# A change to a kernel

A Trainium2 kernel in raw Bass. Each change is traced through the code before it is run; then its result is given, and at the end why.

## The inputs

From the reference program:

~~~python
D_MODEL = 1024
BATCH = 1
SEQ = 256
DEPTH = 2
N_MIXERS = 2
N_SB_LAYERS = (DEPTH + 1) // 2
N_MLA_LAYERS = DEPTH // 2
Q_BLOCK = 128
EPS = 1e-6
SB_HEADS = 16
SB_HEAD_DIM = D_MODEL // SB_HEADS
MLA_HEADS = 16
MLA_Q_LORA = 256
MLA_KV_LORA = 128
MLA_NOPE_DIM = 64
MLA_ROPE_DIM = 32
MLA_V_DIM = 64
ROPE_THETA = 10000.0
D_FF = 2816
FFN_RESIDUAL_WEIGHT = 0.5
N_NORMS_PER_LAYER = 6
N_A_LAYERS = DEPTH // 2
N_B_LAYERS = DEPTH - N_A_LAYERS
M_HEADS = 4
M_DV = D_MODEL // M_HEADS
M_DK = M_DV // 2
M_CHUNK = 64
GATE_CAP = 15.0
M_QK_W = M_HEADS * M_DK
M_V_W = M_HEADS * M_DV
M_IN_COLS = 2 * M_QK_W + 2 * M_V_W + 2 * M_HEADS
M_SPLITS = [M_QK_W, 2 * M_QK_W, 2 * M_QK_W + M_V_W, 2 * M_QK_W + 2 * M_V_W, 2 * M_QK_W + 2 * M_V_W + M_HEADS]
A_HEAD_DIM = 64
A_Q_HEADS = D_MODEL // A_HEAD_DIM
A_KV_HEADS = 4
A_GROUP = A_Q_HEADS // A_KV_HEADS
WINDOW = 128
ROPE_DIM = A_HEAD_DIM // 4
ROPE_THETA_2 = 500000.0
D_FF_2 = 4 * D_MODEL
PLE_DIM = 256
LN_EPS = 1e-5
def setup_inputs(seed=0):
    out = dict(first_inputs(seed))
    for name, value in second_inputs(seed + 1).items():
        if name != "x":
            out[name + "_2"] = value
    return out
def setup_inputs(seed=0):
    import zlib
    import numpy as np
    out = dict(_drawn_inputs(seed))
    spreads = {}
    factors = {'a_b_igate_2': 64.0,
     'a_head_norm_g_2': 36.907,
     'kv_b_2': 8.0,
     'b_b_q_2': 50.167,
     'b_sinks_2': 8.0,
     'b_b_o_2': 4.262,
     'ple_b_gate_2': 8.0}
    for name, (base, spread) in spreads.items():
        noise = np.random.default_rng([zlib.crc32(name.encode()), seed]).standard_normal(out[name].shape)
        drawn = base * np.exp(spread * noise) if base else spread * noise
        out[name] = __import__('jax').numpy.asarray(drawn.astype(out[name].dtype))
    for name, factor in factors.items():
        out[name] = (out[name] * factor).astype(out[name].dtype)
    return out
~~~

## The kernel

This version passes the check below. Parts that the changes do not touch are left out, as marked.

~~~python
from contextlib import ExitStack
import numpy as np
import concourse.bass as bass
from concourse import mybir
F32 = mybir.dt.float32
F32R = mybir.dt.float32r
I32 = mybir.dt.int32
ALU = mybir.AluOpType
ACT = mybir.ActivationFunctionType
AX = mybir.AxisListType
P = 128
S = 256
T = S // P
D = 1024
KD = D // P
BANK = 512
RAW = 2
RING = 4
UNIT = 2048
# ... lines 20 to 26 left out
HEADS = 16
HD = 64
PAIRS = HEADS // 2
QB = 3 * P
# ... lines 31 to 36 left out
M_HEADS = 4
M_DK = 128
M_DV = 256
# ... lines 40 to 49 left out
class Chain:
# ... lines 51 to 56 left out
    def count(self, ins):
        self.n += 1
        ins.then_inc(self.sem, 1)
def inverse_frequencies(theta, width):
    return (np.float32(theta) ** (-(np.arange(0, width, 2, dtype=np.float32) / np.float32(width)))).astype(np.float32)
def build(nc, a, out):
    ctx = ExitStack()
    with ctx:
# ... lines 65 to 69 left out
        xn = sb("scratch_rows", [P, T, D])
        xT = sb("turned_halves", [P, 2, KD, S], F32R)
        xTh, xTl = xT[:, 0], xT[:, 1]
        raw = sb("weights_raw", [P, RAW, UNIT])
        whi = sb("weights_high", [P, RING, UNIT], F32R)
        wlo = sb("weights_low", [P, RING, UNIT], F32R)
# ... lines 76 to 85 left out
        with nc.sbuf_tensor("work_front", [P, 9216], F32), nc.sbuf_tensor("softplus_halves", [P, 2, 4, QB], F32R) as halves, \
                nc.sbuf_tensor("exact_masks", [P, 4, P], F32R) as sb_masks:
            sb_high, sb_low = halves[:, 0], halves[:, 1]
        work = sb("work", [P, 13312])
        probs_T = sb("probs_turned", [P, 2, QB])
        neg_tri = sb("minus_lower", [P, P])
        neg_ones = sb("minus_ones", [P, P])
# ... lines 93 to 103 left out
        att_stat = sb("attention_stat", [P, 5, 2 * HEADS])
# ... lines 105 to 107 left out
        acc = ctx.enter_context(nc.psum_tensor("acc", [P, T, D], F32))
        wk = ctx.enter_context(nc.psum_tensor("wk", [P, 4, BANK], F32))
# ... lines 110 to 115 left out
        unit_done = sem("unit_done")
# ... lines 117 to 126 left out
        var_ready = sem("variance_ready")
        dev_ready = sem("deviation_ready")
# ... lines 129 to 186 left out
        plan, at = [], 0
# ... lines 188 to 210 left out
        def slot(tensor, u, k):
            return ring(tensor, u).rearrange("p (k n) -> p k n", k=k)
        NARROW = {}
        for name, U, _ in plan:
# ... lines 215 to 237 left out
        def column_half(c):
            return slice(c * BANK, (c + 1) * BANK)
# ... lines 240 to 247 left out
        sb_q = work[:, 0:2048].rearrange("p (j s) -> p j s", s=S)
        sb_k = work[:, 2048:4096].rearrange("p (j s) -> p j s", s=S)
        sb_v = work[:, 4096:6144].rearrange("p (t d) -> p t d", t=T)
        sb_a = work[:, 6144:6144 + 4 * QB].rearrange("p (b n) -> p b n", b=4)
        sb_e = work[:, 7680:7680 + 4 * QB].rearrange("p (b n) -> p b n", b=4)
        mla_q = work[:, 0:3072].rearrange("p (t h w) -> p t h w", t=T, h=HEADS)
        mla_qT = work[0:MLA_W, 3072:7168].rearrange("p (h s) -> p h s", s=S)
        mla_kT = work[0:MLA_W, 7168:11264].rearrange("p (h s) -> p h s", s=S)
        mla_v = work[:, 11264:13312].rearrange("p (t d) -> p t d", t=T)
        swa_q = work[:, 0:2048].rearrange("p (t h w) -> p t h w", t=T, h=HEADS)
        swa_kv = work[:, 2048:3072].rearrange("p (t n) -> p t n", t=T)
        swa_qT = work[:, 3072:5120].rearrange("p (j s) -> p j s", s=S)
        swa_kT = work[:, 7168:7680].rearrange("p (a s) -> p a s", s=S)
        swa_pairs = swa_q.rearrange("p t (j e) w -> p t j (e w)", e=2)
        hid_flat = hid.rearrange("p b n -> p (b n)")
        def head(name, n):
            return 8 * (n // 8) + 4 * (n % 2) + n % 8 // 2 if name == "swa" else n
        def raised(name, h):
# ... lines 266 to 279 stand in the diff
        ml_inv, ml_var, ml_half, ml_rs, ml_scale = [
            ml_small[:, c:c + 8] for c in (112, 120, 128, 136, 144)]
# ... lines 282 to 294 stand in the diff
        cos2 = trig[:, 80:96].rearrange("p (t n) -> p t n", t=T)
        NMAX, SUMS, RECIP, SINKX, SMALL = range(5)
        ATT = ("rows_kept_v", "roped", "fill_ready", "fill_a", "fill_v", "v_kept", "scores_ready",
               "max_ready", "probs_ready", "probs_turned", "probs_kept", "out_ready", "sum_read")
        mla_s = {n: sem("mla_" + n) for n in ATT + ("in_ready", "q_rows", "v_first", "k_copied", "squares", "c_scaled", "c_read",
                                                    "c_rows", "cq_turned", "k_kept", "ckv_turned", "cq_high", "ckv_high", "cq_kept",
                                                    "ckv_kept")}
        swa_s = {n: sem("swa_" + n) for n in ATT + ("scores_read", "roped_v", "sink_exp")}
        p_loaded = sem("ple_rows_loaded")
        ple_s = {n: sem("ple_" + n) for n in ("turned", "high", "kept", "biased", "gate", "projected", "half_projected", "times")}
        half_ready = sem("last_half_ready")
        whole = work[:, 12288:12800]
        ple_rows = work[:, 12800:13312].rearrange("p (t n) -> p t n", t=T)
        def sb_out(j, r=slice(0, S)):
            if j < 6:
                return hTh[:, j // 2, j % 2, r], hTl[:, j // 2, j % 2, r]
            return xTh[:, j, r], xTl[:, j, r]
        def sb_rows(n):
            return wk[:, n, :] if n < 2 else acc[:, n % 2, BANK:D]
        def rope(E, order, rows, sin, cos, n, at, tiles=range(T)):
# ... lines 315 to 317 left out
            prods = [work[:, at + j * size:at + (j + 1) * size]
                     .rearrange("p (t h n) -> p t h n", t=T, h=heads) for j in range(4)]
            x1, x2 = rows[:, :, :, 0:n], rows[:, :, :, n:2 * n]
            for t in tiles:
                c = cos[:, t, :].unsqueeze(1).broadcast_to([P, heads, n])
                s_ = sin[:, t, :].unsqueeze(1).broadcast_to([P, heads, n])
                for dst, src, by in ((0, x1, c), (1, x2, s_), (2, x2, c), (3, x1, s_)):
                    last = E.tensor_tensor(prods[dst][:, t], src[:, t], by, ALU.mult)
                    if not (t == tiles[-1] and dst == 3):
                        order.count(last)
            order.link(last)
            for t in tiles:
                last = E.tensor_tensor(x1[:, t], prods[0][:, t], prods[1][:, t], ALU.subtract)
                order.count(last)
                last = E.tensor_tensor(x2[:, t], prods[2][:, t], prods[3][:, t], ALU.add)
# ... lines 333 to 341 left out
        def _(sp):
            opened = []
            def load(u, src, k, n):
# ... lines 345 to 350 left out
                if raw_at[u] == RAW:
                    for name, at, _ in plan:
                        if name in ("sb", "mla", "mlstm") and (raw_before[u] or 0) < at < u:
                            sp.wait_ge(*((sbs["out_ready"], HEADS) if name == "sb" else (mixed, MIXED_AT[name] + 2 * T)))
                sp.dma_start(slot(raw, u, k)[:, :, 0:n], src).then_inc(landed[raw_at[u]], 16)
# ... lines 356 to 438 left out
            sp.dma_start(out_d[:, 1, BANK:D], x[:, 1, BANK:D]).then_inc(out_stored, 16)
            sp.wait_ge(out_stored, 48)
        @block.gpsimd
        def _(pool):
# ... lines 443 to 452 left out
            nc.gpsimd.memset(neg_ones[:, :], -1.0).then_inc(pool_chain, 1)
# ... lines 454 to 459 left out
            for col, theta, width in ((0, 10000.0, ROPE), (16, 500000.0, ROPE2)):
                for j, f in enumerate(inverse_frequencies(theta, width)):
                    ins = nc.gpsimd.memset(inv_freq[:, col + j:col + j + 1], float(f))
                    ins.then_inc(freq_ready, 1)
# ... lines 464 to 473 left out
            for j, b in enumerate(("a_b_igate_2", "a_b_fgate_2")):
                pool.dma_start(gate_bias[j * M_HEADS:(j + 1) * M_HEADS, 0:1],
                               a[b][0].rearrange("(h o) -> h o", o=1)).then_inc(ml["bias_loaded"], 16)
            pool.dma_start(sinks[:, :], a["b_sinks_2"][0].partition_broadcast(P)).then_inc(sinks_loaded, 16)
            def mla_stage():
                pool.wait_ge(trig_ready, 1)
                pool.wait_ge(mla_s["ckv_kept"], 4)
                pool.dma_start(mla_kT[NOPE:MLA_W, 1:HEADS, :],
                               mla_kT[NOPE:MLA_W, 0:1, :].broadcast_to([ROPE, HEADS - 1, S])).then_inc(mla_s["k_copied"], 16)
            def mlstm_stage(s, nv):
                if s:
# ... lines 485 to 490 stand in the diff
                sel = ml_select.rearrange("p (h n) -> p h n", n=P)
                nc.gpsimd.affine_select(out=sel, in_=sel, compare_op=ALU.not_equal, fill=-1.0, base=0,
                                        pattern=[[-1, M_HEADS], [0, P]], channel_multiplier=1).then_inc(ml["consts"], 1)
                pool.wait_ge(vec_loaded[nv % 3], 16 * (nv // 3 + 1))
                for t in range(T):
                    pool.wait_ge(ml["o_kept"], t + 1)
                    nc.gpsimd.tensor_tensor(ml_gate[:, t, :], ml_gate[:, t, :], vec[:, nv % 3, :],
                                            ALU.mult).then_inc(ml["gated"], 1)
            def swa_stage():
# ... lines 500 to 531 left out
        def _(pe):
            def wait_unit(u):
                pe.wait_ge(unit_ready, u + 1)
            def product(dst, left, right, first, last):
                (lh, ll), (rh, rl) = left, right
                nc.tensor.matmul(dst, lh, rh, start=first, stop=False)
                nc.tensor.matmul(dst, lh, rl, start=False, stop=False)
                return nc.tensor.matmul(dst, ll, rh, start=False, stop=last)
            fresh, mix_fresh = [None] * T, [None]
            def turn_half(name, c):
                for t in range(T):
                    pe.wait_ge(mixed, MIXED_AT[name] + T * c + t + 1)
                    for k in range(4 * c, 4 * c + 4):
                        at = (k % 2) * S + t * P
# ... lines 546 to 571 left out
            def pair_rows(dst, b, t, weights, k0):
                r = slice(t * P, (t + 1) * P)
                wait_turned(b, t, turned_high)
                for k in (2 * b, 2 * b + 1):
                    wh, wl = weights(k - k0)
# ... lines 577 to 584 left out
            def half_up(u, h, bank):
                wh, wl = slot(whi, u, 8), slot(wlo, u, 8)
# ... lines 587 to 591 left out
            def group_up(u, bank):
                wait_unit(u)
                half_up(u, 0, bank)
                half_up(u, 1, bank).then_inc(unit_done, 1)
            def joined_half(u, h, bank):
                wh, wl = slot(whi, u, 8), slot(wlo, u, 8)
# ... lines 598 to 610 left out
            def high_rows(dst, t, weights, pairs, k0):
                r = slice(t * P, (t + 1) * P)
                for b in pairs:
                    wait_turned(b, t, turned_high)
                    for k in (2 * b, 2 * b + 1):
                        wh, wl = weights(k - k0)
# ... lines 617 to 626 left out
            def group_piece(u, j, apart):
                wh, wl = slot(whi, u + j, 8), slot(wlo, u + j, 8)
                return (lambda t: acc[:, t, j * apart:j * apart + GW]), (lambda k: (wh[:, k, :], wl[:, k, :])), range(KD // 2), 0
            def tile_piece(u, j, dst, n):
                wh, wl = slot(whi, u + j, 4), slot(wlo, u + j, 4)
# ... lines 632 to 661 left out
            def open_joint(u, turn_second):
                both = slice(u % RING, u % RING + 2)
                wh = whi[:, both, :].rearrange("p u (k n) -> p k u n", k=8)
                wl = wlo[:, both, :].rearrange("p u (k n) -> p k u n", k=8)
# ... lines 666 to 681 left out
            def down_tile(u, b, t, first, last):
                wh, wl = slot(whi, u, 2), slot(wlo, u, 2)
# ... lines 684 to 709 left out
            def row_tile(u, dst, k0, t, n):
                wh, wl = slot(whi, u, 4), slot(wlo, u, 4)
                for b in (k0 // 2, k0 // 2 + 1):
                    mm = pair_rows(dst, b, t, lambda k: (wh[:, k, 0:n], wl[:, k, 0:n]), k0)
# ... lines 714 to 728 left out
                                mm.then_inc(result, 1)
                    else:
                        for h in range(2):
                            wait_unit(u + h)
                            for t in range(T):
                                mm = row_tile(u + h, dst(t, c), 4 * h, t, n)
                            mm.then_inc(unit_done, 1)
            def out_product(U, name, o):
                mix_fresh[0] = o
# ... lines 738 to 744 stand in the diff
                            mm.then_inc(unit_done, 1)
                        if (c, t) == ((1, 0) if name == "mlstm" else (0, 1)):
                            turn_half(name, 1)
                for t in range(T):
                    for c in range(2):
                        if t == 0:
                            wait_unit(U + 2 + c)
                        mm = row_tile(U + 2 + c, acc[:, t, c * BANK:(c + 1) * BANK], 4, t, BANK)
                        if t == T - 1:
# ... lines 754 to 758 left out
            def ffn(U, H, turn_second, between):
# ... lines 760 to 771 left out
                for r in range(2, FG):
# ... lines 773 to 779 left out
                    else:
                        group_up(up, 2)
# ... lines 782 to 812 left out
            def sb_stage(U, turn_second):
                row_product(U, lambda t, c: acc[:, t, c * BANK:(c + 1) * BANK], turn_second=turn_second)
                def group(n, half):
                    if half == 0:
                        wait_unit(U + 4 + n)
                        if n >= 4:
                            pe.wait_ge(sbs["k_kept" if n % 2 else "q_kept"], n // 2)
                    wh, wl = slot(whi, U + 4 + n, 8), slot(wlo, U + 4 + n, 8)
# ... lines 821 to 826 left out
                def out_tile(u, c, k0, t):
                    wait_unit(u)
                    wh, wl = slot(whi, u, 4), slot(wlo, u, 4)
# ... lines 830 to 833 left out
                def scores(p):
                    pe.wait_ge(sbs["q_kept"], p // 2 + 1)
                    pe.wait_ge(sbs["k_kept"], p // 2 + 1)
                    if p >= 2:
                        pe.wait_ge(sbs["weights_ready"], 2 * p - 2)
# ... lines 839 to 858 left out
                def values(p):
                    pe.wait_ge(sbs["weights_ready"], 2 * p + 2)
# ... lines 861 to 866 left out
                    for o, w, at in heads:
                        nc.tensor.matmul(o[:, P:S], sb_v[:, 1, at:at + HD], w[:, S:QB], start=False, stop=True,
                                         skip_group_check=True).then_inc(sbs["out_ready"], 1)
# ... lines 870 to 874 left out
                pe.wait_ge(sbs["v_kept"], 1)
# ... lines 876 to 936 left out
                    nc.tensor.matmul(acc[:, 1, c], p[:, S:QB], v(h, 1), start=False, stop=True).then_inc(sm["out_ready"], 1)
# ... lines 938 to 958 left out
            def mla_stage(U, turn_second):
# ... lines 960 to 974 left out
                def q_tile(u, t, dsts):
                    wait_unit(u)
                    wh, wl = slot(whi, u, 2), slot(wlo, u, 2)
# ... lines 978 to 1023 left out
                wh, wl = whi[:, u % RING, :], wlo[:, u % RING, :]
                for j in range(PAIRS):
# ... lines 1026 to 1028 left out
                    if f >= 6:
                        pe.wait_ge(mla_s["k_kept"], f - 5)
# ... lines 1031 to 1035 left out
                def v_tile(t):
                    wh, wl = slot(whi, u, HEADS), slot(wlo, u, HEADS)
# ... lines 1038 to 1045 left out
                def q_bank_free(f):
                    if f < 14:
                        pe.wait_ge(mla_s["k_kept"], f - 5)
# ... lines 1049 to 1054 left out
                def scores(h):
# ... lines 1056 to 1065 left out
                    nc.tensor.matmul(s[:, P:QB], q[:, P:S], k, start=True, stop=True).then_inc(mla_s["scores_ready"], 1)
# ... lines 1067 to 1079 left out
            def mlstm_stage(U, turn_second, o):
# ... lines 1081 to 1083 left out
                wh, wl = slot(whi, u, 8), slot(wlo, u, 8)
                for k in range(KD):
                    mm = product(wk[0:8, 0, 0:S], (wh[:, k, 0:8], wl[:, k, 0:8]), (xTh[:, k, :], xTl[:, k, :]), k == 0, k == KD - 1)
                mm.then_inc(unit_done, 1)
                group_up(U + 5, 1)
                group_up(U + 6, 2)
                pe.wait_ge(ml["gates_ready"], 1)
                for j, rows in enumerate((ML_PRE, ML_FORGET)):
                    mm = nc.tensor.matmul(wk[0:M_HEADS, 3, j * S:(j + 1) * S], ident[0:8, j * M_HEADS:(j + 1) * M_HEADS], rows,
# ... lines 1093 to 1099 stand in the diff
                for j, rows in enumerate((ML_G, ML_FLOOR)):
                    for t in range(T):
# ... lines 1102 to 1114 stand in the diff
                    nc.tensor.matmul(z[:, S:QB], k[:, P:S], q[:, P:S], start=True, stop=True).then_inc(ml["scores_ready"], 1)
# ... lines 1116 to 1133 stand in the diff
                for h in range(M_HEADS):
                    scores(h)
                v_unit(1)
                v_unit(2)
                pe.wait_ge(ml["v_kept"], 1)
                outputs(0)
                outputs(1)
                v_unit(3)
                turn_half("mlstm", 0)
                pe.wait_ge(ml["v_kept"], 2)
                outputs(2)
                outputs(3)
            def swa_stage(U, turn_second):
                pe.wait_ge(ple_s["times"], 1)
                row_product(U, lambda t, c: acc[:, t, BANK:D], halves=1, turn_second=turn_second, by_unit=True)
                row_product(U + 2, lambda t, c: acc[:, t, 0:BANK], halves=1)
                pe.wait_ge(swa_s["rows_kept_v"], 1)
                def second_half(h, t):
                    return row_tile(U + 4 + h, acc[:, t, BANK:D], 4 * h, t, BANK)
# ... lines 1153 to 1169 left out
                def scores(p):
# ... lines 1171 to 1178 left out
                    for s, q, kk in heads:
                        nc.tensor.matmul(s[:, P:QB], q[:, P:S], kk, start=True, stop=True,
                                         skip_group_check=True).then_inc(swa_s["scores_ready"], 1)
                def turn_late():
                    pe.wait_ge(swa_s["roped"], 2)
                    for b in range(2):
                        for e in range(2):
                            for t in range(T):
                                at = BANK + e * S + t * P
# ... lines 1188 to 1190 left out
            def ple_stage(U, n, turn_second):
# ... lines 1192 to 1194 left out
                wh, wl = slot(whi, u, 2), slot(wlo, u, 2)
# ... lines 1196 to 1252 left out
        def _(act):
            chain = Chain(act, act_chain)
            A = nc.scalar.activation
            next_unit, sums, first_sums, halves = [0], [0], [0], [0]
            def split(u):
# ... lines 1258 to 1260 left out
                A(part(whi, u), part(raw, u), ACT.Copy).then_inc(high_ready, 1)
# ... lines 1262 to 1265 left out
            def root_mean_square(src, t, at, half=False):
                sums[0] += 1
                A(xn[:, t, :], src, ACT.Square, accum_out=stat[:, at:at + 1]).then_inc(squared, 1)
                act.wait_ge(squared, sums[0])
                A(stat[:, at + 2:at + 3], stat[:, at:at + 1], ACT.Sqrt, scale=(4.0 if half else 1.0) / D,
                  bias=eps[:, 1:2] if half else eps[:, 0:1]).then_inc(std_ready, 1)
            def square_halves(t, src, waits, at, scale):
                for c in range(2):
                    act.wait_ge(*waits[c])
                    if c == 0:
                        A(xn[:, t, column_half(c)], src[:, column_half(c)], ACT.Square,
                          accum_out=stat[:, 34 + at:35 + at]).then_inc(half_squared, 1)
                    else:
                        sums[0] += 1
                        A(xn[:, t, column_half(c)], src[:, column_half(c)], ACT.Square, accum_out=stat[:, at:at + 1]).then_inc(squared, 1)
# ... lines 1281 to 1283 left out
                A(stat[:, at + 2:at + 3], stat[:, at:at + 1], ACT.Sqrt, scale=scale / D,
                  bias=stat[:, 40 + at:41 + at]).then_inc(std_ready, 1)
            def keep_turned(m, gain, t, pairs=range(KD // 2)):
                r = slice(t * P, (t + 1) * P)
                for b in pairs:
# ... lines 1289 to 1292 left out
                    else:
                        for k in (2 * b, 2 * b + 1):
                            ins = A(xTh[:, k, r], wk[:, b, t * S + (k % 2) * P:t * S + (k % 2 + 1) * P], ACT.Copy,
# ... lines 1296 to 1473 left out
            def attention(name, o, sm, sink):
# ... lines 1475 to 1481 left out
                for h in range(HEADS):
                    act.wait_ge(sm["max_ready"], h + 1)
                    for t, c in ((0, slice(0, P)), (1, slice(P, QB))):
                        e, at = raised(name, h)[:, c], 2 * head(name, h) + t
                        ins = A(e, e, ACT.Exp, bias=att_stat[:, NMAX, at:at + 1], accum_out=att_stat[:, SUMS, at:at + 1])
# ... lines 1487 to 1499 left out
            def mla_stage(U, o):
# ... lines 1501 to 1509 left out
                def keep_cq(t):
                    act.wait_ge(mla_s["cq_turned"], t + 1)
                    for k in range(2):
                        ins = A(xTh[:, k, t * P:(t + 1) * P], wk[:, 0, k * S + t * P:k * S + (t + 1) * P], ACT.Copy,
# ... lines 1514 to 1635 left out
        def _(dve):
# ... lines 1637 to 1646 left out
            def split_half(u, c):
# ... lines 1648 to 1650 left out
                ins = V.tensor_tensor(ring(wlo, u)[:, k], ring(raw, u)[:, k], ring(whi, u)[:, k].bitcast(F32), ALU.subtract)
# ... lines 1652 to 1654 left out
            def keep_turned(m, gain, t, pairs=range(KD // 2)):
                r = slice(t * P, (t + 1) * P)
                for b in pairs:
# ... lines 1658 to 1661 left out
                    else:
                        for k in (2 * b, 2 * b + 1):
                            ins = V.scalar_tensor_tensor(xTl[:, k, r], wk[:, b, t * S + (k % 2) * P:t * S + (k % 2 + 1) * P],
# ... lines 1665 to 1677 left out
            def scale_rows(t):
# ... lines 1679 to 1681 left out
                if t == 0:
                    ins = V.tensor_scalar(scales[:, :], ident[:, :], y, None, ALU.mult)
                else:
                    ins = V.tensor_scalar(xn[:, t, :], x[:, t, :], y, None, ALU.mult)
# ... lines 1686 to 1827 left out
            def sb_stage(U):
# ... lines 1829 to 1850 left out
                for m, mask in enumerate((neg_tri, neg_ones, ident, later)):
                    ins = V.tensor_copy(sb_masks[:, m, :], mask[:, :])
# ... lines 1853 to 1855 left out
                for t in range(T):
                    ins = V.tensor_copy(sb_v[:, t, :], acc[:, t, :])
# ... lines 1858 to 1885 left out
            def attention(name, o, U, sm, scale, bias, sink, after_two):
                def maxima(h):
                    dve.wait_ge(sm["scores_ready"], h + 1)
# ... lines 1889 to 1894 left out
                    V.tensor_reduce(both[:, 1:2], e[:, P:QB], AX.X, ALU.max, negate=True).then_inc(sm["max_ready"], 1)
                def pair_maxima(p):
                    dve.wait_ge(sm["scores_ready"], 2 * p + 2)
                    if p >= 2:
                        dve.wait_ge(sm["probs_turned"], 2 * p - 2)
                    at = (2 * p) % 4 * QB
                    e = hid_flat[:, at:at + 2 * QB].rearrange("p (e n) -> p e n", e=2)
                    V.scalar_tensor_tensor(e, wk[:, 0:2, 0:QB], scale, bias[:, :].unsqueeze(1).broadcast_to([P, 2, QB]),
                                           ALU.mult, ALU.add).then_inc(sm["scores_read"], 2)
# ... lines 1904 to 1916 left out
                def outputs(c):
                    dve.wait_ge(sm["out_ready"], 8 * c + 8)
# ... lines 1919 to 1924 left out
                    for t in range(T):
                        ins = V.tensor_tensor(xn[:, t, c * BANK:(c + 1) * BANK].rearrange("p (h w) -> p h w", w=HD),
                                              acc[:, t, c * BANK:(c + 1) * BANK].rearrange("p (h w) -> p h w", w=HD),
                                              r[:, :, t:t + 1].broadcast_to([P, 8, HD]), ALU.mult)
                        ins.then_inc(mixed, 1)
                for h in range(HEADS):
# ... lines 1931 to 1938 left out
                    if sink and h == 7:
                        dve.wait_ge(sm["fill_ready"], 5)
                        V.tensor_copy(swa_qT[:, 6:8, :], acc[:, 1, BANK:D].rearrange("p (e s) -> p e s", e=2)).then_inc(sm["fill_v"], 1)
# ... lines 1942 to 1948 left out
            def mla_stage(U, outs):
                k_rows = xn[:, :, 3 * P + NOPE:3 * P + MLA_W]
                def scale_cq(t):
                    dve.wait_ge(mla_s["squares"], 2 * t + 2)
                    chain.link(V.reciprocal(stat[:, 28 + 2 * t:30 + 2 * t], stat[:, 20 + 2 * t:22 + 2 * t]))
                    V.tensor_scalar(xn[:, t, 0:Q_LORA], acc[:, t, 0:Q_LORA], stat[:, 28 + 2 * t:29 + 2 * t],
                                    None, ALU.mult).then_inc(mla_s["c_scaled"], 1)
                def read_ckv(t):
                    chain.count(V.memset(xn[:, t, 3 * P:3 * P + NOPE], 0.0))
                    chain.count(V.tensor_copy(k_rows[:, t], acc[:, t, 3 * P:MLA_IN]))
                    V.tensor_scalar(xn[:, t, Q_LORA:3 * P], acc[:, t, Q_LORA:3 * P], stat[:, 29 + 2 * t:30 + 2 * t],
                                    None, ALU.mult).then_inc(mla_s["c_read"], 1)
# ... lines 1961 to 1964 left out
                def lows_cq(t):
                    r = slice(t * P, (t + 1) * P)
                    dve.wait_ge(mla_s["cq_high"], t + 1)
                    for k in range(2):
                        V.scalar_tensor_tensor(xTl[:, k, r], wk[:, 0, k * S + t * P:k * S + (t + 1) * P],
                                               gain_cols[:, 96 + k:97 + k], xTh[:, k, r].bitcast(F32),
                                               ALU.mult, ALU.subtract).then_inc(mla_s["cq_kept"], 1)
                def lows_ckv(t):
                    r = slice(t * P, (t + 1) * P)
                    dve.wait_ge(mla_s["ckv_high"], t + 1)
                    V.scalar_tensor_tensor(xTl[:, 2, r], wk[:, 1, r], gain_cols[:, 98:99], xTh[:, 2, r].bitcast(F32),
                                           ALU.mult, ALU.subtract).then_inc(mla_s["ckv_kept"], 1)
# ... lines 1977 to 1990 left out
                V.tensor_copy(work[:, 1536 + D:1536 + D + BANK], wk[:, 3, :]).then_inc(mla_s["fill_v"], 1)
                V.tensor_copy(work[:, 1536:1536 + D], acc[:, 1, :]).then_inc(mla_s["rows_kept_v"], 1)
# ... lines 1993 to 1997 left out
                def keep_v():
                    dve.wait_ge(unit_done, U + 5)
                    V.tensor_copy(mla_v[:, 1, :], acc[:, 1, :]).then_inc(mla_s["v_kept"], 1)
# ... lines 2001 to 2003 left out
            def mlstm_stage(U, outs):
# ... lines 2005 to 2009 left out
                chain.link(V.tensor_scalar(ML_PRE, ML_PRE, GATE_CAP, None, ALU.mult))
                V.tensor_scalar(ML_LOG.bitcast(I32), ML_PRE.bitcast(I32), 0x7fffffff, None,
                                ALU.bitwise_and).then_inc(ml["abs"], 1)
                split_to(U + 7)
                dve.wait_ge(ml["log"], 1)
                V.scalar_tensor_tensor(ML_FORGET, ML_PRE, 0.0, ML_LOG, ALU.min, ALU.subtract).then_inc(ml["gates_ready"], 1)
                chain.link(V.memset(ML_ONES, 1.0))
                split_to(U + 8)
                dve.wait_ge(ml["gates_turned"], 1)
                chain.link(V.tensor_tensor_scan(ML_F, ML_ONES, wk[0:M_HEADS, 3, S:2 * S], 0.0, ALU.mult, ALU.add))
                chain.link(V.tensor_tensor(ML_G, wk[0:M_HEADS, 3, 0:S], ML_F, ALU.subtract))
                chain.link(V.tensor_tensor_scan(ML_M, ML_G, ML_G, 0.0, ALU.max, ALU.max))
                V.tensor_tensor(ML_FLOOR, ML_F, ML_M, ALU.add).then_inc(ml["m_ready"], 1)
                split_to(U + 9)
                dve.wait_ge(ml["cols_turned"], 1)
                V.tensor_copy(ml_small[:, 32:48], wk[:, 3, 0:16]).then_inc(ml["cols_kept"], 1)
                dve.wait_ge(ml["cols_kept"], 1)
                for h in range(M_HEADS):
                    dve.wait_ge(ml["spread"], h // 2 + 1)
                    minus_m = wk[:, 1 + h // 2, (h % 2) * S:(h % 2 + 1) * S]
                    e = ml_decay[:, h, :]
                    V.scalar_tensor_tensor(e[:, 0:S], minus_m, ml_cols[:, 0, 0, h:h + 1], ml_bound[:, 0:S], ALU.add, ALU.min)
                    V.scalar_tensor_tensor(e[:, S:QB], minus_m[:, P:S], ml_cols[:, 0, 1, h:h + 1], ml_bound[:, S:QB],
                                           ALU.add, ALU.min).then_inc(ml["bounded"], 1)
# ... lines 2034 to 2056 stand in the diff
                    chain.link(V.reciprocal(den, den))
                    var = ml_var[:, 4 * p:4 * p + 4].rearrange("p (h t) -> p h t", t=T)
                    chain.link(V.tensor_tensor(var, ml_moments[:, 2 * p:2 * p + 2, :, 1], den, ALU.mult))
                    V.tensor_tensor(var, var, den, ALU.mult).then_inc(ml["var_ready"], 1)
# ... lines 2061 to 2068 stand in the diff
                    chain.link(V.tensor_tensor(ml_scale[:, n], ml_rs[:, n], ml_inv[:, n], ALU.mult))
                    for t in range(T):
                        for h in (2 * p, 2 * p + 1):
                            c, j = slice(h * M_DV, (h + 1) * M_DV), T * h + t
                            ins = V.tensor_scalar(xn[:, t, c], xn[:, t, c], ml_scale[:, j:j + 1], None, ALU.mult)
                            ins.then_inc(mixed, 1) if h % 2 else chain.count(ins)
                split_to(U + 10)
                keep_k(0)
                keep_k(1)
                split_to(U + 11)
                for h in range(M_HEADS):
                    dve.wait_ge(ml["decay_ready"], h + 1)
                    dve.wait_ge(ml["scores_ready"], h + 1)
                    V.tensor_tensor(ml_scores[:, h, :], wk[:, h, 0:QB], ml_decay[:, h, :],
                                    ALU.mult).then_inc(ml["weights_ready"], 1)
# ... lines 2084 to 2094 left out
            def swa_stage(U, outs, nv):
# ... lines 2096 to 2098 left out
                for t in range(T):
                    ins = V.tensor_tensor(swa_kv[:, t, :], acc[:, t, BANK:D], vec[:, nv % 3, 0:BANK], ALU.add)
                ins.then_inc(swa_s["rows_kept_v"], 1)
# ... lines 2102 to 2104 left out
                def keep_rows(c):
                    dve.wait_ge(unit_done, U + 4 + 2 * c)
                    n = slice(c * BANK, (c + 1) * BANK)
                    for t in range(T):
                        ins = V.tensor_tensor(swa_q[:, t, 8 * c:8 * c + 8, :].rearrange("p (i e) w -> p e i w", e=2),
# ... lines 2110 to 2113 left out
                    ins.then_inc(swa_s["rows_kept_v"], 1)
# ... lines 2115 to 2126 left out
            def leave_norm(s, U, norms, nv, bias, m, moments):
# ... lines 2128 to 2136 left out
                def normalize(t):
# ... lines 2138 to 2140 left out
                    if t and moments:
                        dve.wait_ge(dev_ready, T * norms + t + 1)
                    else:
                        V.bn_aggr(mean_var, halves).then_inc(var_ready, 1)
                        dve.wait_ge(var_ready, T * norms + t + 1)
                    chain.link(V.scalar_tensor_tensor(row, row, mean_var[:, 0:1], vec[:, nv % 3, :],
                                                      ALU.add if t and moments else ALU.subtract, ALU.mult))
                    dve.wait_ge(dev_ready, T * norms + t + 1)
                    y = stat[:, 8 + t:9 + t]
                    chain.link(V.reciprocal(y, stat[:, 2 + t:3 + t]))
                    for c, ready in enumerate((x_half, x_ready)):
                        n = column_half(c)
                        V.scalar_tensor_tensor(row[:, n], row[:, n], y, vec[:, (nv + 1) % 3, n], ALU.mult, ALU.add).then_inc(ready, 1)
# ... lines 2154 to 2176 left out
            def leave_ple(s, U, n, nv, m):
                dve.wait_ge(vec_loaded[nv % 3], 16 * (nv // 3 + 1))
                for t in range(T):
# ... lines 2180 to 2183 left out
                    V.tensor_tensor(xn[:, t, :], acc[:, t, :], vec[:, nv % 3, :], ALU.add).then_inc(ple_s["biased"], 1)
# ... lines 2185 to 2194 left out
                def add(t):
                    V.tensor_tensor(x[:, t, :], x[:, t, :], xn[:, t, :], ALU.add).then_inc(x_ready, 1)
                chain.link(times(0))
                add(0)
                if U == TOTAL:
                    dve.wait_ge(ple_s["gate"], T * n + 2)
                    for c, done in enumerate((half_ready, x_ready)):
# ... lines 2202 to 2207 left out
                        V.tensor_tensor(x[:, 1, q], x[:, 1, q], xn[:, 1, q], ALU.add).then_inc(done, 1)
# ... lines 2209 to 2297 left out
~~~

## The check

Each version is built for the chip and then run in the instruction-level simulator with its race detector on. The run must end, and the outputs must be finite and agree with the reference within bounds. A version can fail by a data race, a semaphore race, a deadlock, NaN or inf, wrong values, a read of memory that it has not written, or a refusal by the build. The simulator fills memory that was never written with NaN and refuses most reads of bytes that still belong to an earlier tile. The race detector takes semaphore waits and drains, with what follows from them, as order. Queue order serves between TensorE's matmuls and transposes, except in the row-tile case below; on another engine it does not order a compute instruction's write after an earlier compute instruction's read, whatever the distance. It also counts as data races, when nothing orders them, two engines on one PSUM bank and 32-partition quadrant, reads included; two matmuls from different row tiles of one tiling mode into one bank and quadrant; and two Pool instructions in which different Q7 cores both read or both write the same 16 partitions, the cores being counted from each operand's start partition. A wait on an engine's compute instruction covers its earlier compute instructions. Most reads of SBUF or PSUM bytes last written under another tensor's name are refused, padding included.

## Change 1, to the kernel above

~~~diff
--- before.py
+++ after.py
@@ -266,14 +266,15 @@
             return hid_flat[:, (h % 4) * QB:(h % 4 + 1) * QB] if name == "swa" else hid[:, h % 3, 0:QB]
         ml_q = work[:, 0:1024].rearrange("p (h s) -> p h s", s=S)
         ml_k = work[:, 1024:2048].rearrange("p (h s) -> p h s", s=S)
-        ml_v = work[:, 2048:4096].rearrange("p (t d) -> p t d", t=T)
+        ML_VW = M_DV + 1
+        ml_v = work[:, 11008:11008 + T * M_HEADS * ML_VW].rearrange("p (t h w) -> p t h w", t=T, w=ML_VW)
         ml_gate = work[:, 4096:6144].rearrange("p (t d) -> p t d", t=T)
         ml_scores = work[:, 6144:7680].rearrange("p (h n) -> p h n", n=QB)
         ml_decay = work[:, 7680:9216].rearrange("p (h n) -> p h n", n=QB)
-        ml_bound = work[:, 9216:9600]
-        ml_select = work[0:M_HEADS, 9600:10112]
-        ML_ONES, ML_F, ML_G, ML_M, ML_FLOOR = [work[0:M_HEADS, c:c + S] for c in range(10112, 10112 + 5 * S, S)]
-        ml_small = work[:, 11392:11392 + 152]
+        ml_bound = probs_T[:, 0, :]
+        ml_select = work[0:M_HEADS, 10496:11008]
+        ML_ONES, ML_F, ML_G, ML_M, ML_FLOOR = [work[0:M_HEADS, c:c + S] for c in range(9216, 9216 + 5 * S, S)]
+        ml_small = att_stat.rearrange("p a b -> p (a b)")[:, 0:152]
         ML_PRE, ML_LOG, ML_FORGET = [work[0:2 * M_HEADS, c:c + S] for c in range(6144, 6144 + 3 * S, S)]
         ml_cols = ml_small[:, 32:48].rearrange("p (c t h) -> p c t h", c=2, t=T)
         ml_moments = ml_small[:, 96:112].rearrange("p (h t c) -> p h t c", t=T, c=2)
@@ -282,13 +283,10 @@
         ml = {n: sem("mlstm_" + n) for n in (
             "consts", "bias_loaded", "o_kept", "gated", "biased", "tanh", "abs", "log", "gates_ready", "gates_turned",
             "m_ready", "floor_ready", "cols_turned", "spread", "cols_kept", "bounded", "decay_ready", "q_kept", "k_kept",
-            "v_kept", "scores_ready", "weights_ready", "out_ready", "den_read", "var_ready", "dev_ready")}
+            "v_kept", "scores_ready", "weights_ready", "out_ready", "den_read", "out_read", "var_ready", "dev_ready")}
         def ml_out(h, t):
-            return acc[:, t, h * M_DV:(h + 1) * M_DV] if h < 2 else wk[:, h, t * M_DV:(t + 1) * M_DV]
-        def ml_den(p):
-            if p == 0:
-                return wk[:, 0:2, QB:QB + T]
-            return acc[:, 0, BANK:BANK + 2 * T].rearrange("p (h t) -> p h t", t=T)
+            at = BANK * (h // 2)
+            return wk[:, 2 * (h // 2) + t, 0:ML_VW] if h % 2 else acc[:, t, at:at + ML_VW]
         sin1 = trig[:, 0:32].rearrange("p (t n) -> p t n", t=T)
         sin2 = trig[:, 32:48].rearrange("p (t n) -> p t n", t=T)
         cos1 = trig[:, 48:80].rearrange("p (t n) -> p t n", t=T)
@@ -485,6 +483,7 @@
                     pool.wait_ge(x_ready, T * s)
                 order.count(nc.gpsimd.memset(ml_bound, 0.0))
                 order.link(nc.gpsimd.memset(ml_select, 0.0))
+                nc.gpsimd.memset(ml_v[:, :, :, M_DV:ML_VW], -1.0).then_inc(ml["consts"], 1)
                 d = diagonal(ml_bound)
                 nc.gpsimd.affine_select(out=d, in_=d, compare_op=ALU.is_ge, fill=MASKED, base=0,
                                         pattern=[[0, 2], [1, P]], channel_multiplier=-1).then_inc(ml["consts"], 1)
@@ -738,7 +737,7 @@
                 for c in range(2):
                     wait_unit(U + c)
                     if name == "mlstm" and c:
-                        pe.wait_ge(ml["den_read"], 2)
+                        pe.wait_ge(ml["out_read"], 1)
                     for t in range(T):
                         mm = row_tile(U + c, acc[:, t, c * BANK:(c + 1) * BANK], 0, t, BANK)
                         if t == T - 1:
@@ -1093,7 +1092,7 @@
                                           start=True, stop=True)
                 mm.then_inc(ml["gates_turned"], 1)
                 group_up(U + 7, 0)
-                pe.wait_ge(ml["consts"], 2)
+                pe.wait_ge(ml["consts"], 3)
                 pe.wait_ge(ml["m_ready"], 1)
                 pe.wait_ge(ml["floor_ready"], 1)
                 pe.wait_ge(ml["q_kept"], 2)
@@ -1102,13 +1101,22 @@
                         mm = nc.tensor.transpose(wk[:, 3, 8 * j + 4 * t:8 * j + 4 * t + 4], rows[:, t * P:(t + 1) * P],
                                                  ident[0:M_HEADS, 0:M_HEADS])
                 mm.then_inc(ml["cols_turned"], 1)
-                for h in range(M_HEADS):
-                    mm = nc.tensor.matmul(wk[:, 1 + h // 2, (h % 2) * S:(h % 2 + 1) * S],
-                                          ml_select[:, h * P:(h + 1) * P], ML_M, start=True, stop=True)
-                    if h % 2:
-                        mm.then_inc(ml["spread"], 1)
-                pe.wait_ge(ml["cols_kept"], 1)
-                group_up(U + 8, 3)
+                pe.wait_ge(ml["o_kept"], T)
+                wait_unit(U + 8)
+                wh, wl = slot(whi, U + 8, 8), slot(wlo, U + 8, 8)
+                for half in range(2):
+                    c = slice(half * P, (half + 1) * P)
+                    for k in range(KD):
+                        mm = product(acc[:, 0, BANK + half * S:BANK + (half + 1) * S], (wh[:, k, c], wl[:, k, c]),
+                                     (xTh[:, k, :], xTl[:, k, :]), k == 0, k == KD - 1)
+                        if half and k == KD - 1:
+                            mm.then_inc(unit_done, 1)
+                        if k % 4 == 2:
+                            h = 2 * half + k // 4
+                            mm = nc.tensor.matmul(wk[:, 1 + h // 2, (h % 2) * S:(h % 2 + 1) * S],
+                                                  ml_select[:, h * P:(h + 1) * P], ML_M, start=True, stop=True)
+                            if h % 2:
+                                mm.then_inc(ml["spread"], 1)
                 def scores(h):
                     z, q, k = wk[:, h, :], ml_q[:, h, :], ml_k[:, h, :]
                     nc.tensor.matmul(z[:, 0:S], k[:, 0:P], q, start=True, stop=True)
@@ -1116,18 +1124,15 @@
                 def outputs(h):
                     pe.wait_ge(ml["weights_ready"], h + 1)
                     w = ml_scores[:, h, :]
-                    for rhs, dst in ((lambda t: ml_v[:, t, h * M_DV:(h + 1) * M_DV], lambda t: ml_out(h, t)),
-                                     (lambda t: neg_ones[:, 0:1], lambda t: ml_den(h // 2)[:, h % 2, t:t + 1])):
-                        nc.tensor.matmul(dst(0), w[:, 0:P], rhs(0), start=True, stop=True)
-                        nc.tensor.matmul(dst(1), w[:, P:S], rhs(0), start=True, stop=False)
-                        mm = nc.tensor.matmul(dst(1), w[:, S:QB], rhs(1), start=False, stop=True)
-                    mm.then_inc(ml["out_ready"], 1)
+                    nc.tensor.matmul(ml_out(h, 0), w[:, 0:P], ml_v[:, 0, h, :], start=True, stop=True)
+                    nc.tensor.matmul(ml_out(h, 1), w[:, P:S], ml_v[:, 0, h, :], start=True, stop=False)
+                    nc.tensor.matmul(ml_out(h, 1), w[:, S:QB], ml_v[:, 1, h, :], start=False,
+                                     stop=True).then_inc(ml["out_ready"], 1)
                 def v_unit(n):
                     wait_unit(U + 9 + n)
                     for t in range(T):
                         mm = row_tile(U + 9 + n, acc[:, t, (n // 2) * BANK:(n // 2 + 1) * BANK], 4 * (n % 2), t, BANK)
                     mm.then_inc(unit_done, 1)
-                pe.wait_ge(ml["o_kept"], T)
                 v_unit(0)
                 pe.wait_ge(ml["k_kept"], 2)
                 pe.wait_ge(ml["bounded"], M_HEADS)
@@ -2034,23 +2039,25 @@
                 def keep_k(j):
                     dve.wait_ge(unit_done, U + 8 + j)
                     V.tensor_copy(ml_k[:, 2 * j:2 * j + 2, :].rearrange("p h s -> p (h s)"),
-                                  wk[:, 3 * j, :]).then_inc(ml["k_kept"], 1)
+                                  acc[:, 0, BANK:D] if j else wk[:, 0, :]).then_inc(ml["k_kept"], 1)
                 def keep_v(c):
                     dve.wait_ge(unit_done, U + 11 + 2 * c)
                     n = slice(c * BANK, (c + 1) * BANK)
                     for t in range(T):
-                        ins = V.tensor_copy(ml_v[:, t, n], acc[:, t, n])
+                        ins = V.tensor_copy(ml_v[:, t, 2 * c:2 * c + 2, 0:M_DV], acc[:, t, n].rearrange("p (h w) -> p h w", w=M_DV))
                     ins.then_inc(ml["v_kept"], 1)
                 def normalize(p):
                     dve.wait_ge(ml["out_ready"], 2 * p + 2)
                     js = range(4 * p, 4 * p + 4)
                     for j in js:
-                        chain.count(V.bn_stats(ml_small[:, 48 + 6 * j:54 + 6 * j], ml_out(j // T, j % T)))
+                        chain.count(V.bn_stats(ml_small[:, 48 + 6 * j:54 + 6 * j], ml_out(j // T, j % T)[:, 0:M_DV]))
                     den = ml_inv[:, 4 * p:4 * p + 4].rearrange("p (h t) -> p h t", t=T)
-                    V.tensor_scalar(den.bitcast(I32), ml_den(p).bitcast(I32), 0x7fffffff, None,
-                                    ALU.bitwise_and).then_inc(ml["den_read"], 1)
+                    for e in range(2):
+                        for t in range(T):
+                            V.tensor_scalar(den[:, e, t:t + 1].bitcast(I32), ml_out(2 * p + e, t)[:, M_DV:ML_VW].bitcast(I32),
+                                            0x7fffffff, None, ALU.bitwise_and).then_inc(ml["den_read"], 1)
                     dve.wait_ge(dve_chain, chain.n)
-                    dve.wait_ge(ml["den_read"], p + 1)
+                    dve.wait_ge(ml["den_read"], 4 * p + 4)
                     for j in js:
                         chain.count(V.bn_aggr(ml_small[:, 96 + 2 * j:98 + 2 * j], ml_small[:, 48 + 6 * j:54 + 6 * j]))
                     chain.link(V.tensor_tensor(den, den, ml_cols[:, 1, :, 2 * p:2 * p + 2].rearrange("p t h -> p h t"), ALU.max))
@@ -2061,8 +2068,12 @@
                     for j in js:
                         h, t = j // T, j % T
                         c = slice(h * M_DV, (h + 1) * M_DV)
-                        chain.count(V.scalar_tensor_tensor(xn[:, t, c], ml_out(h, t), ml_moments[:, h, t, 0:1],
-                                                           ml_gate[:, t, c], ALU.subtract, ALU.mult))
+                        ins = V.scalar_tensor_tensor(xn[:, t, c], ml_out(h, t)[:, 0:M_DV], ml_moments[:, h, t, 0:1],
+                                                     ml_gate[:, t, c], ALU.subtract, ALU.mult)
+                        if (h, t) == (2, 1):
+                            ins.then_inc(ml["out_read"], 1)
+                        else:
+                            chain.count(ins)
                     dve.wait_ge(ml["dev_ready"], p + 1)
                     n = slice(4 * p, 4 * p + 4)
                     chain.link(V.reciprocal(ml_rs[:, n], ml_half[:, n]))
~~~

### Trace

1. The hunks, in order.
- H1: `ml_v` moves to `work[:, 11008:13064]`, shape [P, 2, 4, 257]; `ml_bound` becomes `probs_T[:, 0, :]`; the five `ML_*` rows take 9216:10496; `ml_select` takes 10496:11008; `ml_small` becomes `att_stat` columns 0:152.
- H2: new semaphore `out_read`; `ml_out` is 257 wide, even heads in `acc`, odd heads in `wk`; `ml_den` is removed.
- H3: Pool memset of column 256 of `ml_v` to -1, one more `consts` increment.
- H4: `out_product` waits `out_read` 1 in place of `den_read` 2.
- H5: PE waits `consts` 3.
- H6: unit U+8 goes to `acc[:, 0, BANK:D]`, with the spread matmuls interleaved; the `o_kept` wait moves up; the `cols_kept` wait is removed.
- H7: `outputs` issues three matmuls with N = 257.
- H8: `keep_k(1)`, `keep_v`, `bn_stats` and four `den_read` increments per pair.
- H9: the centring op of (h, t) = (2, 1) increments `out_read` in place of the chain.

2. Space and names in H1. 2·4·257 = 2056 and 11008 + 2056 = 13064. That overlaps `whole` (12288:12800) and `ple_rows` (12800:13312). Is a live PLE row overwritten? The `p_loaded` DMA is left out, so this stays open. `att_stat` holds 5·32 = 160 columns, which covers 152. `ml_bound` is memset by Pool under `probs_T` before its first read. The printed reads of `ml_small` each follow their own write; the ScalarE lines that write `ml_half` are left out.

3. `consts` in H3 and H5. Three Pool instructions increment it: the new memset and two `affine_select`. The wait for 3 is the full count, so all three have finished. The new memset writes `work` 11008 onward. The next Pool instruction works on `probs_T`, and the one after on `work` 10496:11008, so the bytes are disjoint. `keep_v` writes only `0:M_DV` of each head, so the -1 column survives until `outputs` reads it.

4. H6, banks. `acc` is [P, 2, 1024]: four banks, (t, half). `wk` has four more. Unit U+8 writes `acc[:, 0, 512:768]` for half 0 and `768:1024` for half 1, one bank. Half 1's `start=True` at k = 0 clears the written bits of the whole bank, but half 0 has finished its eight k steps by then. The Trainium skill, "PSUM — Partial Sum Buffer", states that this clears bits and leaves data. The spread matmuls come at k = 2 and 6 (h = 0, 1, then 2, 3), in `wk` banks 1 and 2. They do not touch the open group's bank. All operands start at partition 0.

5. H6, waits. `unit_done` rises once, on the last product. `mm` is reassigned only after that test, and k = 7 is not a spread step. `spread` rises at h = 1 and h = 3, matching `h // 2 + 1`. The earlier reader of `acc` is covered by `pe.wait_ge(ml["o_kept"], T)`, now placed ahead of the write.

6. Removed `cols_kept` wait. The next PE write to `wk` bank 3 is `scores(3)`. PE first waits `bounded` 4. That DVE increment comes after `dve.wait_ge(ml["cols_kept"], 1)`, which closes the copy out of bank 3.

7. `keep_k(1)` reads `acc[:, 0, BANK:D]`. `v_unit(0)` writes `acc[:, t, 0:BANK]`, other banks. The next write to that bank is `v_unit(2)`, after `pe.wait_ge(ml["k_kept"], 2)`, which orders it.

8. `outputs`, by head.
- h = 0 writes `acc[:, t, 0:257]`, after `v_kept` 1.
- h = 1 writes `wk` banks 0 and 1, whose scores were read by `weights_ready` 1 and 2; it waits 2.
- h = 2 writes `acc[:, t, 512:769]`, after `v_kept` 2.
- h = 3 writes `wk` banks 2 and 3, after `weights_ready` 4.

257 fp32 values fit one bank. Each (h, t) now has its own bank, so only one group is open per bank.

9. `turn_half("mlstm", 0)` presumably writes `wk`; its target lines are left out. It waits `mixed`, which rises on the final scaling ops of `normalize(0)`, after every PSUM read of heads 0 and 1. A wait on a DVE instruction covers the earlier ones. Which banks `outputs(3)` shares with the turned data cannot be read from the printed lines.

10. `den_read` reaches 4 after pair 0 and 8 after pair 1, matching `4 * p + 4`. In `out_product`, c = 0 overwrites `acc[:, t, 0:512]` (head 0), ordered by the `mixed` wait of step 9. c = 1 overwrites `acc[:, t, 512:1024]` (head 2). Its last reader is the centring op at j = 5, (2, 1), which increments `out_read`. That wait covers j = 4 and the `den` reads too.

11. H9 on DVE itself. In `normalize(1)`, js = 4, 5, 6, 7. Say the chain stands at n. j = 4 gives n+1, j = 5 gives no chain count, j = 6 gives n+2, j = 7 gives n+3. The write of `xn[:, 1, 512:768]` at j = 5 is read in place by `V.tensor_scalar(xn[:, t, c], xn[:, t, c], ml_scale...)` at t = 1, h = 2. Is it ordered? The Trainium skill, "VectorE: DVE Perf Modes", warns that a same-engine read-after-write needs a semaphore. Between the two stand `chain.link(V.reciprocal(ml_rs...))` and `chain.link(V.tensor_tensor(ml_scale...))`. The body of `link` is left out. Its uses, such as reciprocal followed by a pointer-scalar read in `scale_cq`, only make sense as count plus wait. A wait on the reciprocal's count covers the earlier DVE op j = 5. `chain.n` and the semaphore skip j = 5 together, so the counts agree.

12. Values. Column 256 gives the sum of weights times -1, the quantity `neg_ones[:, 0:1]` gave. The `bitwise_and` takes its magnitude. `den[:, e, t]` matches the (h t) layout of `ml_inv`. Each new DVE op has one PSUM tensor input with 4-byte elements. The halves at 512 and 768 give (h s) order for `ml_k` heads 2 and 3; `group_up`'s weight slicing is partly left out, and `c` takes 128 columns per head.

13. New Pool memset against earlier users of `work` 11008:13064. `mla_kT` and `mla_v` lie there. `pool.wait_ge(x_ready, T * s)` precedes the memset and follows the earlier stage. `probs_T` and `att_stat` are also last used in that earlier attention; Pool's memset of `probs_T` sits behind the same wait.

14. Weighing. No printed line gives a certain fault. Two points rest on omitted lines: the overlap of `ml_v` with `whole` and `ple_rows`, and the banks used by `turn_half` against `outputs(3)`. Either would show as a race or as wrong values. The riskiest printed access is the c = 1 overwrite of head 2's `acc` banks, closed by `pe.wait_ge(ml["out_read"], 1)`. The forecast is a pass.

Verdict before the run: it passes the check (chance of passing: 66 in 100).

### Result

The version passed the check. It also gave the right result on a Trainium2 chip.

## Why change 1 passed

A near version failed with a data race:

~~~text
PsumBankConflict: PSUM bank conflict (core 0): DVE READ(wk) and the earlier PE WRITE(wk) both use PSUM bank 5, partitions 0-31, and nothing orders them: the earlier instruction is PE instruction #5494 and engine DVE is only synchronized with PE instructions through #5481.
Prior Instruction I-6853 :  PE Matmult out=[dt.float32@wk_set+768:[[2048, 128], [1, 256]]] in=[dt.float32@work_set+9984:[[13312, 4], [1, 256]], dt.float32@work_set+10624:[[13312, 4], [1, 128]]] start_tensor_calc=True stop_tensor_calc=True tile_size=(32, 128) tile_position=(0, 0)  update:S[mlstm_spread]++1
[cut]
~~~

From that version to this one (the hunks that bear on the fault; 2 others are left out):

~~~diff
--- before.py
+++ after.py
@@ -1117,6 +1114,8 @@
                         if k % 4 == 2:
                             h = 2 * half + k // 4
-                            nc.tensor.matmul(wk[:, 1 + h // 2, (h % 2) * S:(h % 2 + 1) * S], ml_select[:, h * P:(h + 1) * P], ML_M,
-                                             start=True, stop=True).then_inc(ml["spread"], 1)
+                            mm = nc.tensor.matmul(wk[:, 1 + h // 2, (h % 2) * S:(h % 2 + 1) * S],
+                                                  ml_select[:, h * P:(h + 1) * P], ML_M, start=True, stop=True)
+                            if h % 2:
+                                mm.then_inc(ml["spread"], 1)
                 def scores(h):
                     z, q, k = wk[:, h, :], ml_q[:, h, :], ml_k[:, h, :]
@@ -2032,5 +2031,5 @@
                 dve.wait_ge(ml["cols_kept"], 1)
                 for h in range(M_HEADS):
-                    dve.wait_ge(ml["spread"], h + 1)
+                    dve.wait_ge(ml["spread"], h // 2 + 1)
                     minus_m = wk[:, 1 + h // 2, (h % 2) * S:(h % 2 + 1) * S]
                     e = ml_decay[:, h, :]
~~~

The tightest spot is the spread matmuls, now issued among the products of unit U+8. Heads 0 and 1 share `wk` bank 1; heads 2 and 3 share bank 2. The check counts two engines on one bank and quadrant as a race, and the Trainium skill, "PSUM — Partial Sum Buffer", states that different addresses within a bank and quadrant still collide. Two lines keep it right: `if h % 2:` before `mm.then_inc(ml["spread"], 1)`, and `dve.wait_ge(ml["spread"], h // 2 + 1)`. DVE enters a bank only after both writes to it.

The near version incremented per head and waited `h + 1`. Its message names the write: `wk_set+768` is 512 + 256, the second half of `wk` bank 1, which is bank 5 after the four banks of `acc`. `work_set+10624` is 10496 + 128, the `ml_select` block of head 1, and `work_set+9984` is `ML_M`. The reader is likely head 0's `scalar_tensor_tensor` on `minus_m`, released by `spread` 1. The gap from #5481 to #5494 is 13, which fits four products of three matmuls plus head 1's matmul, so #5481 is likely head 0's. The near version on a chip: not run.

The trace in hindsight. Step 5 held the deciding lines but only matched counts ("`spread` rises at h = 1 and h = 3"); it did not ask whether DVE could read a bank during PE's second write, and step 14 ranked the `out_read` wait as riskiest instead. Steps 2, 9, 11, 12 and 13 rested on left-out lines: the `p_loaded` DMA, the targets of `turn_half`, the body of `link`, the slicing in `group_up`, the last users of `probs_T` and `att_stat`. The pass settles these for the check: the `ml_v` overlap with `whole` and `ple_rows`, and `turn_half` against `outputs(3)`, gave no race and no wrong value.

To carry over. When matmuls that fill two halves of one PSUM bank are moved or spread among other PE work, check that the reader's wait covers every write to that bank and quadrant that is not otherwise ordered against the read; here the semaphore is raised only by the last write to each bank, and the wait value counts banks, not halves.
